# A change to a kernel

A Trainium2 kernel in raw Bass. Each change is traced through the code before it is run; then its result is given, and at the end why.

## The inputs

From the reference program:

~~~python
D_MODEL = 2048
BATCH = 1
SEQ = 512
DEPTH = 1
DEC_BATCH = 8
DEC_SEQ = 4
PAST_LEN = 4096
PAGE_SIZE = 128
HEAD_DIM = 128
N_META = 16
H_ATT = D_MODEL // 256
H_CONV = D_MODEL // 512
H_MLSTM = D_MODEL // 512
D_ATT = H_ATT * HEAD_DIM
D_CONV = H_CONV * HEAD_DIM
D_MLSTM = H_MLSTM * HEAD_DIM
D_MIX = D_ATT + D_CONV + D_MLSTM
CONV_WIDTH = 3
D_FF = 4 * D_MODEL
Q_BLOCK = 128
CHUNK = 128
D_IN = 3 * D_ATT + 3 * D_CONV + 4 * D_MLSTM + 2 * H_MLSTM
ALPHA = (2 * DEPTH) ** 0.25
BETA_INIT = (8 * DEPTH) ** -0.25
SB_SCALE = HEAD_DIM ** -0.5
SB_BIAS_INIT = -6.0
MLSTM_K_SCALE = HEAD_DIM ** -0.5
LN_EPS = 1e-5
RMS_EPS = 1e-6
kernel_name = 'hymba_sb_conv_mlstm_step'
_drawn_inputs = setup_inputs
def setup_inputs(seed: int = 0) -> dict:
    key = jax.random.key(seed)
    ks = jax.random.split(key, 23)
    f32 = jnp.float32
    n_pages = PAST_LEN // PAGE_SIZE
    n_phys = (DEC_BATCH * n_pages * 5) // 4
    def nrm(k, shape, scale=1.0):
        return jax.random.normal(k, shape, f32) * scale
    page_table = jax.random.permutation(ks[4], n_phys)[: DEC_BATCH * n_pages]
    page_table = page_table.reshape(DEC_BATCH, n_pages).astype(jnp.int32)
    return {
        'x_prompt': nrm(ks[0], (BATCH, SEQ, D_MODEL)),
        'x_sample': nrm(ks[1], (DEC_BATCH, DEC_SEQ, D_MODEL)),
        'cache_k': nrm(ks[2], (DEPTH, n_phys, PAGE_SIZE, H_ATT, HEAD_DIM)),
        'cache_v': nrm(ks[3], (DEPTH, n_phys, PAGE_SIZE, H_ATT, HEAD_DIM)),
        'page_table': page_table,
        'state_conv': nrm(ks[5], (DEPTH, DEC_BATCH, CONV_WIDTH - 1, D_CONV)),
        'state_C': nrm(ks[6], (DEPTH, DEC_BATCH, H_MLSTM, HEAD_DIM, HEAD_DIM), 0.1),
        'state_n': nrm(ks[7], (DEPTH, DEC_BATCH, H_MLSTM, HEAD_DIM), 0.1),
        'state_m': nrm(ks[8], (DEPTH, DEC_BATCH, H_MLSTM)),
        'meta_tokens': nrm(ks[9], (N_META, D_MODEL)),
        'w_in': nrm(ks[10], (DEPTH, D_MODEL, D_IN), D_MODEL ** -0.5),
        'sb_bias': SB_BIAS_INIT + nrm(ks[22], (DEPTH, H_ATT), 0.1),
        'conv_w': nrm(ks[11], (DEPTH, CONV_WIDTH, D_CONV), CONV_WIDTH ** -0.5),
        'b_i': nrm(ks[12], (DEPTH, H_MLSTM), 0.1),
        'b_f': 3.0 + nrm(ks[13], (DEPTH, H_MLSTM), 0.5),
        'g_mix': 1.0 + nrm(ks[14], (DEPTH, D_MIX), 0.05),
        'w_out': nrm(ks[15], (DEPTH, D_MIX, D_MODEL), BETA_INIT * D_MIX ** -0.5),
        'ln1_g': 1.0 + nrm(ks[16], (DEPTH, D_MODEL), 0.05),
        'ln1_b': nrm(ks[17], (DEPTH, D_MODEL), 0.02),
        'w_up': nrm(ks[18], (DEPTH, D_MODEL, D_FF), D_MODEL ** -0.5),
        'w_down': nrm(ks[19], (DEPTH, D_FF, D_MODEL), BETA_INIT * D_FF ** -0.5),
        'ln2_g': 1.0 + nrm(ks[20], (DEPTH, D_MODEL), 0.05),
        'ln2_b': nrm(ks[21], (DEPTH, D_MODEL), 0.02),
    }
def setup_inputs(seed=0):
    import zlib
    import numpy as np
    out = dict(_drawn_inputs(seed))
    spreads = {}
    factors = {'ln1_b': 2.687, 'ln2_b': 2.772}
    for name, (base, spread) in spreads.items():
        noise = np.random.default_rng([zlib.crc32(name.encode()), seed]).standard_normal(out[name].shape)
        drawn = base * np.exp(spread * noise) if base else spread * noise
        out[name] = __import__('jax').numpy.asarray(drawn.astype(out[name].dtype))
    for name, factor in factors.items():
        out[name] = (out[name] * factor).astype(out[name].dtype)
    return out
~~~

## The kernel

This version passes the check below. Parts that the changes do not touch are left out, as marked.

~~~python
from contextlib import ExitStack
import concourse.bass as bass
from concourse import mybir
F32 = mybir.dt.float32
F32R = mybir.dt.float32r
I32 = mybir.dt.int32
ALU = mybir.AluOpType
ACT = mybir.ActivationFunctionType
P = 128
D = 2048
KT = D // P
KH = KT // 2
NMETA, SEQ = 16, 512
# ... lines 14 to 16 left out
T = TP + NS
# ... lines 18 to 20 left out
TM = T - NMETA
HALF_M = TM // 2
TT = [(t * P, P if t < 4 else TAIL) for t in range(NTT)]
# ... lines 24 to 66 left out
QCHUNK = 4 * (HA // 2)
# ... lines 68 to 100 left out
def place(u):
    return HA if u == U_GATE else u if u < HA else u + 1
def phase_project(nc, dram, keep):
# ... lines 104 to 108 left out
    with ExitStack() as ctx:
        def sb(name, shape, dt=F32):
            return ctx.enter_context(nc.sbuf_tensor("prj_" + name, shape, dt))
        def sem(name):
            keep["prj_sems"].append(nc.alloc_semaphore("prj_" + name))
# ... lines 114 to 133 left out
        def value(m, q):
            slot = value_slot(m)
# ... lines 136 to 145 left out
        G = ps("G", [P, 4, 512])
        S = ps("S", [P, 2, 512])
# ... lines 148 to 166 left out
        def ending(k):
            return [u for u in range(NUNIT) if unit_chunks(u) - 1 in chunks_of(k)]
        def is_stored(eng, u):
            eng.wait_ge(stored[place(u) % STAGE], 16 * (place(u) // STAGE + 1))
        w_in = dram["w_in"][0].rearrange("(k p) n -> p k n", p=P)
        def load_w(eng, n):
            if n >= RAW:
                eng.wait_ge(lo_done, n - RAW + 1)
            if gate_chunk(n):
                k0 = 8 * (n - QCHUNK)
# ... lines 177 to 320 left out
        def _(pe):
# ... lines 322 to 348 left out
            def chunk(n):
                pe.wait_ge(lo_done, n + 1)
# ... lines 351 to 355 left out
                else:
                    p, part = pair_and_part(n)
                    for j in range(2):
                        if part == 0 and p > 0:
                            pe.wait_ge(evac_done, place(U_GATE) + 1 if 2 * p == HA else place(2 * (p - 1) + j) + 1)
# ... lines 361 to 433 left out
        def _(ac):
# ... lines 435 to 450 left out
            def evac(u):
# ... lines 452 to 455 left out
                at = half_columns(u, 0).start
                banks = G[:, 2 * (u % 2):2 * (u % 2) + 2, 0:(T - at) // 2]
# ... lines 458 to 543 left out
        def _(dv):
# ... lines 545 to 549 left out
            def low(n):
                dv.wait_ge(hi_done, n + 1)
                V.tensor_tensor(wl[n % WH][:, :, :], raw[n % RAW][:, :, :], wh[n % WH][:, :, :].bitcast(F32),
                                ALU.subtract).then_inc(lo_done, 1)
            low(0)
            for n in range(XT):
# ... lines 556 to 558 left out
                V.tensor_tensor(xl[:, 4 * g:4 * g + 4, t0:t0 + r], BANKS[n % 8][:, 0:4 * r].rearrange("p (k r) -> p k r", k=4),
                                xh[:, 4 * g:4 * g + 4, t0:t0 + r].bitcast(F32), ALU.subtract).then_inc(xl_done, 1)
# ... lines 561 to 644 left out
def phase_mix(nc, dram, keep, rest):
# ... lines 646 to 648 left out
    with ExitStack() as ctx:
# ... lines 650 to 704 left out
        G = [ps(f"G{i}", [P, 2, 512]) for i in range(2)]
# ... lines 706 to 782 left out
        def _(pe):
# ... lines 784 to 870 left out
            def similar(m, k):
                q_T, k_T, v_T, o_T = mls[m % 2]
                k0, kr = TT[k]
# ... lines 874 to 884 left out
            def gather(m):
# ... lines 886 to 889 left out
                for t, (t0, r) in enumerate(TT):
                    if t < 4:
                        for k in range(t + 1):
                            k0 = TT[k][0]
                            mm(N[t], ws[k][:, t0 - k0:t0 - k0 + P], v[:, k, :], start=(k == 0), stop=(k == t))
                    else:
                        mm(N[4][0:TAIL, :], ws[4][0:TAIL, :], v[0:TAIL, 4, :], start=True, stop=False)
                        for k in range(4):
                            k0 = TT[k][0]
# ... lines 899 to 1111 left out
        def _(dv):
# ... lines 1113 to 1173 left out
            def arguments(m):
                for n, k in enumerate(ML_ORDER):
                    k0, kr = TT[k]
# ... lines 1177 to 1179 left out
            def weights(m, n):
                k = ML_ORDER[n]
                k0, kr = TT[k]
# ... lines 1183 to 1258 left out
            V.tensor_tensor(rs_lo[:, :], rs, rs_hi[:, :].bitcast(F32), ALU.subtract).then_inc(rs_done, 1)
# ... lines 1260 to 1330 left out
def phase_out(nc, dram, keep, big):
# ... lines 1332 to 1334 left out
    with ExitStack() as ctx:
# ... lines 1336 to 1354 left out
        G = big["G"]
# ... lines 1356 to 1368 left out
        def _(sp):
            w_out = dram["w_out"][0].rearrange("(k p) n -> p k n", p=P)
            w_up = dram["w_up"][0].rearrange("(k p) n -> p k n", p=P)
            def load_w(n):
                src, u = (w_out, n % KT) if n < NPASS else (w_up, n - NPASS)
                for i, ks in enumerate(HALF_K):
                    sp.wait_ge(lo_done, 2 * (n - 2) + i + 1)
                    sp.dma_start(raw[n % 2][:, ks, :], src[:, ks, u * P:(u + 1) * P]).then_inc(raw_full[n % 2], 16)
            def load_x(j):
                c, u = divmod(j, KT)
                if j >= 2:
                    sp.wait_ge(y_done, j - 1)
                at = NMETA + c * HALF_M
# ... lines 1382 to 1397 left out
        def _(po):
            G_ = nc.gpsimd
            G_.memset(eps[:, 1:2], LN_EPS).then_inc(consts, 1)
            for c, cols in enumerate(HALVES):
                for n in range(KT - 1):
                    po.wait_ge(y_done, KT * c + n + 1)
# ... lines 1404 to 1412 left out
        def _(pe):
# ... lines 1414 to 1418 left out
            def unit(j):
                c = j // KT
                pe.wait_ge(lo_done, 2 * (j + 1))
                if j >= 2:
                    pe.wait_ge(y_done, j - 1)
# ... lines 1424 to 1439 left out
            def mean(c):
# ... lines 1441 to 1443 left out
                pe.wait_ge(y_done, KT * (c + 1))
# ... lines 1445 to 1450 left out
            pe.wait_ge(lo_done, 2)
# ... lines 1452 to 1468 left out
            for m in range(2):
                pe.wait_ge(lo_done, 2 * (NPASS + m + 1))
# ... lines 1471 to 1556 left out
        def _(dv):
            V = nc.vector
            step = Chain(dv, dve)
            def split_part(n, i):
                dv.wait_ge(hi_done, 2 * n + i + 1)
                V.tensor_tensor(pieces_l[n % 2][i], raw[n % 2][:, HALF_K[i], :], pieces_h[n % 2][i].bitcast(F32), ALU.subtract)\
                    .then_inc(lo_done, 1)
# ... lines 1564 to 1566 left out
            def low(n, k, c):
                dv.wait_ge(hh_done, n + 1)
                V.tensor_tensor(cell(xl, k, c), hT[:, k, HALVES[c]], cell(xh, k, c).bitcast(F32), ALU.subtract).then_inc(hl_done, 1)
            def residual(j):
# ... lines 1571 to 1575 left out
                V.scalar_tensor_tensor(out, xr[j % 2][:, 1, :], ALPHA, out, ALU.mult, ALU.add).then_inc(y_done, 1)
            def from_centre(n, c):
# ... lines 1578 to 1580 left out
                dv.wait_ge(y_done, KT * c + n + 1)
# ... lines 1582 to 1589 left out
            def off_centre(c):
                off, mean = centre[:, HALVES[c]], shift[:, HALVES[c]]
                dv.wait_ge(shift_done, 2 * c + 2)
                V.tensor_tensor(off, mean, off, ALU.subtract).then_inc(stat_done, 1)
# ... lines 1594 to 1611 left out
            dv.sem_inc(lo_done, 2)
# ... lines 1613 to 1616 left out
            for j in range(NPASS - 1):
                c, u = divmod(j, KT)
                residual(j)
                if j == 0:
                    dv.wait_ge(stat_done, 1)
                    dv.wait_ge(sd1_done, 1)
                    V.tensor_tensor(root_lo[:, :], rs[:, HALVES[1]], root_hi[:, :].bitcast(F32), ALU.subtract).then_inc(stat_done, 1)
# ... lines 1624 to 1669 left out
            V.tensor_tensor(ring_l[0], raw[0][:, HALF_K[0], :], ring_h[0].bitcast(F32), ALU.subtract).then_inc(lo_done, 1)
CH = 6
NBLK = DFF // (2 * P)
NUP = NBLK - 2
NCHK = NUP // CH
NPAIR = KT // 2
def phase_ff(nc, dram, keep, big):
    xh, xl, raw, ring_h, ring_l, y, G = (big[x] for x in ("xh", "xl", "raw", "ring_h", "ring_l", "y", "G"))
    ident, base, region = keep["ident"], keep["base"], big["at"]
    FB = 2
    RING = 3
# ... lines 1681 to 1687 stand in the diff
    W = HALF_M
# ... lines 1689 to 1695 stand in the diff
        th = ctx.enter_context(nc.sbuf_tensor("ff_th", [P, 3, KH, W], F32R))
        tl = ctx.enter_context(nc.sbuf_tensor("ff_tl", [P, 3, KH, W], F32R))
        uh = ctx.enter_context(nc.sbuf_tensor("ff_uh", [P, FB, TM], F32R))
        ul = ctx.enter_context(nc.sbuf_tensor("ff_ul", [P, FB, TM], F32R))
        u2 = keep["small"][:, 0:FB * TM].rearrange("p (a n) -> p a n", a=FB)
        HI = [xh[:, i, :, :] for i in range(4)] + [th[:, i, :, :] for i in range(3)]
# ... lines 1702 to 1707 left out
        def over(name, shape, at, dt=F32):
            return nc.alloc_sbuf_tensor_at("ff_" + name, shape, dt, offset=at)
        XCOMBO = 4 * KH * W
        U_AT = region + 14 * XCOMBO
        SUMS = ("T1", "T3", "T2", "T4")
        COMBOS = 7
        PLACE = (6, 4, 3, 2, 0, 1, 5)
        made = [base[:, KT * T - 4 * W:KT * T + 4 * W], over("made1", [P, 8 * W], U_AT)[:, :]]
        split = [[base[:, (2 * i + j) * COMBOS * W:(2 * i + j + 1) * COMBOS * W] for j in range(2)] for i in range(2)]
# ... lines 1717 to 1725 stand in the diff
        ident_a, select, part_sum, mv, mv_s, eps = (
            over(x, [P, n], spare_at + 8 * D + 16 * WIDE + 4 * at)[:, :]
            for x, n, at in (("ident_a", P, 0), ("select", P, P), ("part_sum", 96, 2 * P), ("mv", 8, 3 * P), ("mv_s", 8, 3 * P + 8), ("eps", 1, 3 * P + 16)))
        stats, stats_s = (over(x, [P, 4, 6], spare_at + 8 * D + 16 * WIDE + 4 * at) for x, at in (("stats", 3 * P + 32), ("stats_s", 3 * P + 64)))
        uh_end, ul_end = (over(f"u{x}_end", [P, FB, TM], spare_at + 26624 + 4 * i * FB * TM, F32R)[:, :, :] for i, x in enumerate("hl"))
        out = [over(f"out{t}", [P, D], after_at + 4 * t * D)[:, :] for t in range(NT)]
        fourth_h, fourth_l = (over(f"fourth_{i}", [P, KH, P], region + 4 * SLOT + 4 * i * KH * P, F32R)[:, :, :] for i in range(2))
        X = [[G[2 * i + d // 2][:, d % 2, :] for d in range(DOWN)] for i in range(2)]
        SAMPLE = MEAN = X[1][3]
        QUARTERS = [slice(WIDE * d, WIDE * (d + 1)) for d in range(DOWN)]
# ... lines 1736 to 1745 left out
        five_full = [sem(f"five_full{i}") for i in range(5)]
        spilled = [sem(f"spilled{i}") for i in range(2)]
        win_in = [sem(f"win_in{i}") for i in range(COMBOS)]
        y_in = [sem(f"y_in{i}") for i in range(2)]
        (hi_done, lo_done, up_done, sum_done, copied, added, relu_done, positive, uh_done, low_done, down_ps, y_done, turned,
         sums_made, combo_hi, combo_lo, y_out, small_in, sample_ps, end_act, end_dve, end_pool, dve, stored) = (
            sem(x) for x in ("hi_done lo_done up_done sum_done copied added relu_done positive uh_done low_done down_ps y_done turned "
                             "sums_made combo_hi combo_lo y_out small_in sample_ps end_act end_dve end_pool dve stored".split()))
        block = ctx.enter_context(nc.Block())
        HALVES = [slice(0, HALF_M), slice(HALF_M, TM)]
        NSUM, NLOW = 16, 17
        FIRST_ADDS = KT
        def part(slot, kp):
            h, c = divmod(slot, 2)
# ... lines 1760 to 1764 left out
        def last_raw(d):
            return flat(Q[LAST_FREE[d]]).rearrange("p (k n) -> p k n", k=FB)
        def tokens(t):
            return slice(P * t, P * (t + 1))
        def base_of(g):
            return FIRST + UP * g
        def product_at(g, n):
            return DOWN + UP * g + n + 1
# ... lines 1773 to 1786 stand in the diff
            return g + 2
        def half_of(b):
            return (b + 1) % 2
        def block_u(b, k, c):
            at = 4 + 2 * (1 - k) + c
            return made[half_of(b)][:, at * W:(at + 1) * W]
# ... lines 1793 to 1796 left out
        def sum_of(b, name):
            at = SUMS.index(name)
            return made[half_of(b)][:, at * W:(at + 1) * W]
        def combos(b):
            return made[half_of(b)][:, 0:COMBOS * W]
        def banks_of(g):
            return [G[2 * (g % 2) + i // 2][:, i % 2, 0:W] for i in range(4)]
        def y_adds(v):
            return FIRST_ADDS + 7 * v
        u2_end = made[half_of(LAST_BLK)][:, 4 * W:8 * W].rearrange("p (a n) -> p a n", a=FB)
        @block.sync
        def _(sp):
            w_up = dram["w_up"][0].rearrange("(k p) n -> p k n", p=P)
            w_down = dram["w_down"][0].rearrange("(b p) n -> p b n", p=P)
            w_pairs = dram["w_down"][0].rearrange("(b h p) n -> p h b n", h=2, p=P)
            def load_up(q, b):
                sp.dma_start(Q[q], w_up[:, KH * (q % 2):KH * (q % 2) + KH, (FB * b + q // 2) * P:(FB * b + q // 2 + 1) * P])\
                    .then_inc(raw_full[q], 16)
            def load_down(q, b, t):
                sp.dma_start(flat(Q[q]).rearrange("p (k n) -> p k n", k=FB), w_down[:, FB * b:FB * (b + 1), t * P:(t + 4) * P])\
                    .then_inc(raw_full[q], 16)
            def load_role(g, role):
                if g < NUP:
# ... lines 1820 to 1828 stand in the diff
                sp.wait_ge(combo_lo, b)
# ... lines 1830 to 1854 stand in the diff
            for d in range(DOWN):
                sp.wait_ge(lo_done, DOWN + d + 1)
                load_role(0, BY_FREE[d])
            sp.wait_ge(y_done, FIRST_ADDS)
            sp.dma_start(dram["y_scratch"], y).then_inc(y_out, 16)
            for g in range(NUP - 1):
                sp.wait_ge(lo_done, base_of(g) + 5)
                load_role(g + 1, 0)
                sp.wait_ge(sum_done, sums_of(g) + 4)
                load_role(g + 1, 3)
                sp.wait_ge(lo_done, base_of(g) + 6)
                load_role(g + 1, 2)
                sp.wait_ge(lo_done, base_of(g) + 7)
# ... lines 1868 to 1926 stand in the diff
                        sp.dma_start(out_all, every_partition(dram[name], D)).then_inc(small_in, 16)
                        for d in range(DOWN):
                            piece = dram[name][:, QUARTERS[d]]
                            sp.dma_start(out_rows[NS * d:NS * (d + 1), :], bass.AP(piece.tensor, piece.offset, [[0, NS], [1, WIDE]]))\
# ... lines 1931 to 1937 stand in the diff
            for d in range(DOWN):
                sp.dma_start(ys[:, QUARTERS[d]], out_s[NS * d:NS * (d + 1), :]).then_inc(stored, 16)
            for t in range(NT - 1):
                sp.wait_ge(end_pool, POOL_AT[f"out {t}"])
                sp.dma_start(yp[tokens(t), :], out[t]).then_inc(stored, 16)
# ... lines 1943 to 1952 left out
        def _(pe):
# ... lines 1954 to 1958 left out
            def up_plain():
                for n, q in enumerate(BY_FREE):
                    pe.wait_ge(lo_done, n + 1)
# ... lines 1962 to 1968 left out
                    last.then_inc(up_done, 1)
            def down_first():
                for d in range(DOWN):
                    n = DOWN + d
                    pe.wait_ge(lo_done, n + 1)
# ... lines 1974 to 1976 left out
                    for i in range(4):
                        t = 4 * d + i
                        if t >= 2:
                            pe.wait_ge(y_done, t - 1)
# ... lines 1981 to 1985 left out
            def seven(g):
                banks, wide = banks_of(g), g < NUP
                v = g - NUP
                for n, (role, x) in enumerate(PRODUCTS):
                    pe.wait_ge(lo_done, base_of(g) + n + 1)
                    if n == 0:
                        if g == 0:
                            pe.wait_ge(copied, 4)
                        elif g == 1:
                            pe.wait_ge(y_done, FIRST_ADDS)
                        elif g < NUP + 2:
                            pe.wait_ge(added, 3 * (g - 1))
                            pe.wait_ge(copied, 4 + 4 * (g - 1))
                        else:
                            pe.wait_ge(y_done, y_adds(v - 1))
                    elif wide and n in (3, 5, 6):
                        pe.wait_ge(copied, 4 + 4 * g + {3: 1, 5: 3, 6: 4}[n])
                    elif n in (3, 5, 6):
                        pe.wait_ge(y_done, y_adds(v) + {3: 1, 5: 4, 6: 5}[n])
                    if wide:
                        hi, lo, nk = HI[x], LO[x], KH
                    else:
                        chunk, p = divmod(v, NPAIR)
                        if p == 0:
                            pe.wait_ge(win_in[n], 32 * (chunk + 1))
                        at = 2 * COMBOS * chunk + 2 * n
                        hi, lo = (window[:, AT_SLOT[(at + j) % NSLOTS], :, :] for j in range(2))
                        nk = CH
                    w_hi, w_lo = ring(ring_h, base_of(g) + n, wide), ring(ring_l, base_of(g) + n, wide)
                    for k in range(nk):
                        last = third(banks[BANK_OF[n]], w_hi[:, k, :], w_lo[:, k, :], hi[:, k, :], lo[:, k, :],
                                     n in OPENS and k == 0, k == nk - 1, onto=n not in OPENS)
                    last.then_inc(up_done, 1)
            def samples():
                pe.wait_ge(relu_done, NBLK)
                for d in range(DOWN):
                    pe.wait_ge(raw_full[LAST_FREE[d]], 16 * NBLK)
                pe.wait_ge(y_done, y_adds(NVISIT))
# ... lines 2024 to 2033 left out
            def down_last(base):
                samples()
                pe.wait_ge(combo_lo, LAST_BLK)
                slots = [(ring_h[(base + d) % RING], ring_l[(base + d) % RING]) for d in range(RING)] + [(fourth_h, fourth_l)]
                for t in range(NT):
                    if t >= 2:
                        pe.wait_ge(end_act, ACT_AT[f"norm {t - 2}"])
                    for d in range(DOWN):
                        if t == 0:
                            pe.wait_ge(lo_done, base + d + 1)
# ... lines 2044 to 2064 left out
            for g in range(NGRP):
                seven(g)
            down_last(base_of(NGRP))
        @block.scalar
        def _(ac):
            A = nc.scalar.activation
            def high(n, src, wide=True):
                if n >= FIRST + RING:
                    ac.wait_ge(up_done, n - FIRST - RING + DOWN + 1)
                elif n >= DOWN + RING:
                    ac.wait_ge(down_ps, 4 * (n - DOWN - RING + 1))
                elif n >= RING:
                    ac.wait_ge(up_done, n - RING + 1)
# ... lines 2078 to 2080 left out
            def turn_high(x, temp, kp, sums):
                ac.wait_ge(sum_done, sums)
# ... lines 2083 to 2086 left out
            for n in range(1, 3):
                high(n, Q[BY_FREE[n]])
            ac.wait_ge(relu_done, 1)
            A(uh[:, :, :], u2, ACT.Copy).then_inc(uh_done, 1)
            for kp in range(4):
# ... lines 2092 to 2098 left out
                high(n, Q[BY_FREE[n % 4]])
            ac.wait_ge(up_done, DOWN)
# ... lines 2101 to 2103 left out
            high(7, Q[BY_FREE[3]])
# ... lines 2105 to 2107 left out
            def high_of(g, n):
                if n in (0, 1, 2):
                    ac.wait_ge(*weights_in(g, PRODUCTS[n][0]))
                else:
                    ac.wait_ge(sum_done, sums_of(g) + {3: 2, 4: 3, 5: 1, 6: 4}[n])
                high(base_of(g) + n, weights_of(g, PRODUCTS[n][0]), g < NUP)
            def copy(out, bank, g, n):
                ac.wait_ge(up_done, product_at(g, n))
                A(out, bank, ACT.Copy).then_inc(copied, 1)
            def next_high(g, n):
                if g + 1 < NGRP:
                    high_of(g + 1, n)
                else:
                    ac.wait_ge(raw_full[LAST_FREE[n]], 16 * NBLK)
                    high(base_of(NGRP) + n, Q[LAST_FREE[n]])
# ... lines 2123 to 2126 left out
                A(whole_u(b), whole_u(b), ACT.Square).then_inc(relu_done, 1)
            def combos_high(b):
                i = half_of(b)
                ac.wait_ge(sums_made, 4 * b)
                if b <= 2:
                    ac.wait_ge(y_out, 16)
# ... lines 2133 to 2161 stand in the diff
                    ac.wait_ge(up_done, product_at(NGRP - NPAIR - 1, 6))
# ... lines 2163 to 2168 stand in the diff
            A(fourth_h, Q[LAST_FREE[3]], ACT.Copy).then_inc(hi_done, 1)
            A(ident_a, ident[:, :], ACT.Copy, scale=ALPHA).then_inc(end_act, 1)
            ac.wait_ge(end_pool, POOL_AT["part_sum"])
            some = part_sum[:, 64:96]
            A(select.rearrange("p (a n) -> p a n", a=4), bass.AP(some.tensor, some.offset, [some.ap[0], [0, 4], some.ap[1]]),
              ACT.Copy, scale=0.25).then_inc(end_act, 1)
# ... lines 2175 to 2201 left out
        def _(dv):
            V = nc.vector
            def low(n, src, wide=True):
                dv.wait_ge(hi_done, n + 1)
                V.tensor_tensor(ring(ring_l, n, wide), src, ring(ring_h, n, wide).bitcast(F32), ALU.subtract).then_inc(lo_done, 1)
            def relu_square(x):
                V.scalar_tensor_tensor(x, x, 0.0, x, ALU.max, ALU.mult).then_inc(relu_done, 1)
            def add_first(t):
                dv.wait_ge(down_ps, t + 1)
                out = two(y[:, first_tile(t), :])
                V.scalar_tensor_tensor(out, G[2 + t % 2][:, :, 0:HALF_M], 1.0 / ALPHA, out, ALU.mult, ALU.add).then_inc(y_done, 1)
            def combine(out, in0, in1, op):
                V.tensor_tensor(out, in0, in1, op).then_inc(sum_done, 1)
            def accumulate(out, in1):
                V.tensor_tensor(out, out, in1, ALU.add).then_inc(added, 1)
            def turn_low(x, temp, kp, n):
                dv.wait_ge(turned, n)
                V.tensor_tensor(pair(LO, x, kp), temp, pair(HI, x, kp).bitcast(F32), ALU.subtract).then_inc(low_done, 1)
            def first_turn(kp):
                dv.wait_ge(low_done, 12 + kp)
                combine(two(u2[:, kp % 2, :]), part(1, kp), part(0, kp), ALU.subtract)
            def first_low(kp):
                turn_low(T1, two(u2[:, kp % 2, :]), kp, 13 + kp)
            def low_of(g, n):
                low(base_of(g) + n, weights_of(g, PRODUCTS[n][0]), g < NUP)
            def next_low(g, n):
                if g + 1 < NGRP:
# ... lines 2229 to 2238 stand in the diff
            def first_sum(g):
                dv.wait_ge(sum_done, sums_of(g) + 2)
                combine(weights_of(g, 0), weights_of(g, 0), weights_of(g, 3), ALU.add)
            def fourth_sum(g):
                combine(weights_of(g, 1), weights_of(g, 1), weights_of(g, 3), ALU.subtract)
            dv.sem_inc(lo_done, 1)
            dv.wait_ge(copied, 2)
            relu_square(u2)
            low(1, Q[BY_FREE[1]])
            dv.wait_ge(uh_done, 1)
            V.tensor_tensor(ul[:, :, :], u2, uh[:, :, :].bitcast(F32), ALU.subtract).then_inc(low_done, 1)
            low(2, Q[BY_FREE[2]])
            for kp in range(4):
# ... lines 2252 to 2255 left out
                combine(a, part(3, kp), part(1, kp), ALU.subtract)
                dv.wait_ge(sum_done, 3 * kp + 1)
                if kp > 0:
                    dv.wait_ge(low_done, 3 * kp + 1)
                combine(b, a, part(0, kp), ALU.add)
                turn_low(T3, a, kp, 3 * kp + 1)
                dv.wait_ge(low_done, 3 * kp + 2)
                combine(a, part(2, kp), b, ALU.subtract)
# ... lines 2264 to 2267 left out
                if kp < 3:
                    low(3 + kp, Q[BY_FREE[(3 + kp) % 4]])
            first_turn(0)
            first_turn(1)
            low(6, Q[BY_FREE[2]])
# ... lines 2273 to 2282 left out
            low(7, Q[BY_FREE[3]])
# ... lines 2284 to 2288 left out
            low_of(0, 0)
            for t in (9, 10, 11, 12):
                add_first(t)
            low_of(0, 1)
            for t in (13, 14, 15):
                add_first(t)
            def last_add(g):
# ... lines 2296 to 2321 stand in the diff
                V.scalar_tensor_tensor(out, src, 1.0 / ALPHA, out, ALU.mult, ALU.add).then_inc(y_done, 1)
            def last_to_y(g):
                v = g - NUP
                dv.wait_ge(up_done, product_at(g, 6))
                dv.wait_ge(y_done, y_adds(v) + 4)
                to_y(y[:, 2 * (v % NPAIR), HALVES[1]], banks_of(g)[2])
            for v in range(NVISIT):
# ... lines 2329 to 2353 stand in the diff
                if v == NVISIT - NPAIR + 1:
# ... lines 2355 to 2360 stand in the diff
                next_low(g, 1)
            last_to_y(NGRP - 1)
            base_n = base_of(NGRP)
            low(base_n + 2, Q[LAST_FREE[2]])
            dv.wait_ge(hi_done, base_n + 4)
            V.tensor_tensor(fourth_l, Q[LAST_FREE[3]], fourth_h.bitcast(F32), ALU.subtract).then_inc(lo_done, 1)
            step = Chain(dv, dve)
            def statistics(t, banks):
                for d in banks:
# ... lines 2370 to 2390 left out
            step(V.tensor_tensor(mv_s[:, 2:3], mv_s[:, 0:1], MEAN[:, 0:1], ALU.subtract))
# ... lines 2392 to 2420 left out
        def _(po):
# ... lines 2422 to 2424 left out
            for b in range(1, NUP + 1):
                po.wait_ge(relu_done, b + 1)
                if b == 1:
                    po.wait_ge(y_out, 16)
                elif b > 2:
                    po.wait_ge(combo_lo, b - 2)
                made_sum(sum_of(b, "T3"), block_u(b, 1, 1), block_u(b, 0, 1), ALU.subtract)
                made_sum(sum_of(b, "T1"), block_u(b, 0, 1), block_u(b, 0, 0), ALU.subtract)
                po.wait_ge(sums_made, 4 * b - 3)
                made_sum(sum_of(b, "T2"), sum_of(b, "T3"), block_u(b, 0, 0), ALU.add)
                po.wait_ge(sums_made, 4 * b - 1)
                made_sum(sum_of(b, "T4"), block_u(b, 1, 0), sum_of(b, "T2"), ALU.subtract)
            po.wait_ge(up_done, product_at(NGRP - NPAIR - 1, 6))
# ... lines 2438 to 2450 left out
def phase_mlp(nc, dram, keep):
    with ExitStack() as ctx:
# ... lines 2453 to 2459 left out
        for n in ("xh", "xl"):
            big[n] = ctx.enter_context(nc.sbuf_tensor("big_" + n, [P, 4, KH, HALF_M], F32R))
        big["G"] = [ctx.enter_context(nc.psum_tensor(f"big_G{i}", [P, 2, 512], F32)) for i in range(4)]
# ... lines 2463 to 2500 left out
def kernel(**inputs):
# ... lines 2502 to 2505 left out
    arrays, dram = {}, {}
# ... lines 2507 to 2509 left out
        dram[name] = nc.dram_tensor("in_" + name, a.shape, mybir.dt.from_np(a.dtype), kind="ExternalInput").ap()
    for name, shape in _OUTS:
        dram[name] = nc.dram_tensor("out_" + name, shape, F32, kind="ExternalOutput").ap()
# ... lines 2513 to 2515 left out
    dram["y_scratch"] = nc.dram_tensor("y_scratch", (P, KT, TM), F32, kind="Internal").ap()
    dram["u_scratch"] = nc.dram_tensor("u_scratch", (NCHK, 2, 7, P, CH, HALF_M), F32, kind="Internal").ap()
# ... lines 2518 to 2520 left out
~~~

## The check

Each version is built for the chip and then run in the instruction-level simulator with its race detector on. The run must end, and the outputs must be finite and agree with the reference within bounds. A version can fail by a data race, a semaphore race, a deadlock, NaN or inf, wrong values, a read of memory that it has not written, or a refusal by the build. The simulator fills memory that was never written with NaN and refuses most reads of bytes that still belong to an earlier tile. The race detector takes semaphore waits and drains, with what follows from them, as order. Queue order serves between TensorE's matmuls and transposes, except in the row-tile case below; on another engine it does not order a compute instruction's write after an earlier compute instruction's read, whatever the distance. It also counts as data races, when nothing orders them, two engines on one PSUM bank and 32-partition quadrant, reads included; two matmuls from different row tiles of one tiling mode into one bank and quadrant; and two Pool instructions in which different Q7 cores both read or both write the same 16 partitions, the cores being counted from each operand's start partition. A wait on an engine's compute instruction covers its earlier compute instructions. Most reads of SBUF or PSUM bytes last written under another tensor's name are refused, padding included.

## Change 1, to the kernel above

~~~diff
--- before.py
+++ after.py
@@ -1681,7 +1681,7 @@
     UP, DOWN = 7, 4
     FIRST = 2 * DOWN
     BY_FREE = (0, 2, 1, 3)
-    LAST_FREE = (0, 3, 1, 2)
+    LAST_FREE = (3, 2, 0, 1)
     NVISIT = NPAIR * NCHK
     NGRP = NUP + NVISIT
     LAST_BLK = NBLK - 1
@@ -1689,7 +1689,6 @@
     Q = [raw[i // 2][:, KH * (i % 2):KH * (i % 2) + KH, :] for i in range(4)]
     all_raw = keep["raw"][:, :, :, :].rearrange("p a k n -> p (a k n)")
     FIVE = [all_raw[:, CH * P * j:CH * P * (j + 1)].rearrange("p (k n) -> p k n", k=CH) for j in range(5)]
-    IN_ORDER = (0, 1, 3, 2)
     with ExitStack() as ctx:
         def sem(name):
             return ctx.enter_context(nc.semaphore("ff_" + name))
@@ -1717,9 +1716,8 @@
         SLOT = 4 * CH * W
         NSLOTS = 20
         window = over("window", [P, NSLOTS, CH, W], region, F32R)
-        BEFORE = ([(0, 0), (3, 1), (8, 1), (11, 3), (1, 4), (2, 4), (6, 4), (7, 4), (18, 7), (19, 7)]
-                  + [(14, 3), (15, 3), (12, 5), (13, 5), (16, 5), (17, 5)] + [(4, 6), (5, 6), (9, 6), (10, 6)])
-        AT_SLOT = [s for s, n in BEFORE]
+        AT_SLOT = (0, 3, 8, 11, 14, 15, 1, 2, 6, 7, 18, 19, 12, 13, 16, 17, 4, 5, 9, 10)
+        FREED_BY = {0: (0,), 1: (1, 2), 3: (3, 4, 5), 4: (6, 7, 8, 9), 5: (10, 11, 12, 13)}
         spare_at, after_at = region + 12 * SLOT, region + 6 * SLOT
         gain, offset = (over(f"vec{i}", [P, D], spare_at + 4 * i * D)[:, :] for i in range(2))
         gain_s, offset_s, rows, out_s = (over(f"sample{i}", [P, WIDE], spare_at + 8 * D + 4 * i * WIDE)[:, :] for i in range(4))
@@ -1773,14 +1771,15 @@
         def sums_of(g):
             return NSUM + 4 * g
         def five_at(g, role):
-            return 4 * (g - NUP) + IN_ORDER.index(role)
+            v = g - NUP
+            return divmod(2 * v + role, 3)[::-1] if role < 2 else (role + 1, v)
         def weights_of(g, role):
-            return Q[role] if g < NUP else FIVE[five_at(g, role) % 5]
+            return Q[role] if g < NUP else FIVE[five_at(g, role)[0]]
         def weights_in(g, role):
             if g < NUP:
                 return raw_full[role], 16 * (g + 2)
-            m = five_at(g, role)
-            return five_full[m % 5], 16 * (m // 5 + 1)
+            place, times = five_at(g, role)
+            return five_full[place], 16 * (times + 1)
         def ring(x, n, wide):
             return x[n % RING] if wide else x[n % RING][:, 0:CH, :]
         def block_of(g):
@@ -1820,9 +1819,9 @@
                     load_up(role, block_of(g))
                     return
                 chunk, p = divmod(g - NUP, NPAIR)
-                k0, m = 1 + CH * chunk, five_at(g, role)
-                sp.dma_start(FIVE[m % 5], w_pairs[:, role % 2, k0:k0 + CH, (2 * p + role // 2) * P:(2 * p + role // 2 + 1) * P])\
-                    .then_inc(five_full[m % 5], 16)
+                k0, place = 1 + CH * chunk, five_at(g, role)[0]
+                sp.dma_start(FIVE[place], w_pairs[:, role % 2, k0:k0 + CH, (2 * p + role // 2) * P:(2 * p + role // 2 + 1) * P])\
+                    .then_inc(five_full[place], 16)
             def spill(b):
                 i = half_of(b)
                 chunk, k = divmod(b - 1, CH)
@@ -1830,25 +1829,10 @@
                 for j in range(2):
                     sp.dma_start(dram["u_scratch"][chunk, j, :, :, k, :].rearrange("c p t -> p c t"),
                                  split[i][j].rearrange("p (c t) -> p c t", c=COMBOS)).then_inc(spilled[i], 16)
-            def fill_window(chunk, n, j):
-                at = 2 * COMBOS * chunk + 2 * n + j
-                slot = AT_SLOT[at % NSLOTS]
-                if at < NSLOTS:
-                    before = BEFORE[at][1]
-                    if before == 7:
-                        sp.wait_ge(combo_lo, NUP)
-                        sp.wait_ge(up_done, product_at(NUP - 1, 2))
-                    else:
-                        sp.wait_ge(up_done, product_at(NUP - 1, before))
-                else:
-                    was, m = divmod(at - NSLOTS, 2 * COMBOS)
-                    sp.wait_ge(up_done, product_at(NUP + NPAIR * was + NPAIR - 1, m // 2))
-                sp.dma_start(window[:, slot, :, :].bitcast(F32), dram["u_scratch"][chunk, j, PLACE[n]]).then_inc(win_in[n], 16)
-            def refill_y(i):
-                tiles = slice(0, 6) if i == 0 else slice(6, KT)
-                sp.wait_ge(y_out, 16)
-                sp.wait_ge(spilled[i], 16 * NUP)
-                sp.dma_start(y[:, tiles, :], dram["y_scratch"][:, tiles, :]).then_inc(y_in[i], 16)
+            def refill_y(p):
+                if p >= 2:
+                    sp.wait_ge(y_done, y_adds(p - 2) + 1)
+                sp.dma_start(y[:, 2 * p:2 * p + 2, :], dram["y_scratch"][:, 2 * p:2 * p + 2, :]).then_inc(y_in[p % 2], 16)
             for d in range(DOWN):
                 sp.wait_ge(lo_done, d + 1)
                 load_down(BY_FREE[d], 0, first_tile(4 * d))
@@ -1868,59 +1852,32 @@
                 load_role(g + 1, 1)
                 spill(g + 1)
             g = NUP - 1
-            refill_y(0)
-            for m in range(3):
-                fill_window(0, m // 2, m % 2)
             sp.wait_ge(lo_done, base_of(g) + 5)
             load_role(g + 1, 0)
-            for m in range(3, 5):
-                fill_window(0, m // 2, m % 2)
+            sp.wait_ge(sum_done, sums_of(g) + 4)
+            load_role(g + 1, 3)
             sp.wait_ge(lo_done, base_of(g) + 6)
             load_role(g + 1, 2)
+            sp.wait_ge(y_out, 16)
+            sp.wait_ge(spilled[0], 16 * NUP)
+            refill_y(0)
             sp.wait_ge(lo_done, base_of(g) + 7)
             load_role(g + 1, 1)
-            load_role(g + 1, 3)
-            for m in range(5, 8):
-                fill_window(0, m // 2, m % 2)
             spill(g + 1)
-            for m in range(8, 14):
-                fill_window(0, m // 2, m % 2)
             refill_y(1)
-            def load_next(g, role):
-                v = g - NUP
-                if role == 0 and v == 0:
-                    sp.wait_ge(sum_done, sums_of(g - 1) + 4)
-                elif role == 0:
-                    sp.wait_ge(lo_done, base_of(g - 1) + 6)
-                elif role == 1:
-                    sp.wait_ge(lo_done, base_of(g) + 5)
-                elif role == 2:
-                    sp.wait_ge(sum_done, sums_of(g) + 4)
-                else:
-                    sp.wait_ge(lo_done, base_of(g) + 7)
-                load_role(g + 1, role)
+            sp.wait_ge(spilled[1], 16 * NUP)
             for v in range(NVISIT - 1):
                 g = NUP + v
-                chunk, p = divmod(v, NPAIR)
-                load_next(g, 0)
-                if p < NPAIR - 1 or chunk == NCHK - 1:
-                    load_next(g, 1)
-                    load_next(g, 2)
-                    load_next(g, 3)
-                    if chunk < NCHK - 1 and 1 <= p <= 6:
-                        fill_window(chunk + 1, (p - 1) // 2, (p - 1) % 2)
-                else:
-                    for j in range(2):
-                        fill_window(chunk + 1, 3, j)
-                    for j in range(2):
-                        fill_window(chunk + 1, 4, j)
-                    load_next(g, 1)
-                    for j in range(2):
-                        fill_window(chunk + 1, 5, j)
-                    load_next(g, 2)
-                    for j in range(2):
-                        fill_window(chunk + 1, 6, j)
-                    load_next(g, 3)
+                sp.wait_ge(lo_done, base_of(g - 1) + 7)
+                load_role(g + 1, 0)
+                sp.wait_ge(lo_done, base_of(g) + 5)
+                load_role(g + 1, 1)
+                sp.wait_ge(sum_done, sums_of(g) + 4)
+                load_role(g + 1, 3)
+                sp.wait_ge(lo_done, base_of(g) + 6)
+                load_role(g + 1, 2)
+                if v < NPAIR - 2:
+                    refill_y(v + 2)
                 if v == NVISIT - NPAIR + 1:
                     sp.wait_ge(up_done, product_at(NGRP - NPAIR - 1, 6))
                     for out_all, out_rows, name in ((gain, gain_s, "ln2_g"), (offset, offset_s, "ln2_b")):
@@ -1931,7 +1888,7 @@
                                 .then_inc(small_in, 16)
             for d, ready in enumerate((5, 6, 7, 7)):
                 sp.wait_ge(lo_done, base_of(NGRP - 1) + ready)
-                sp.wait_ge(sum_done, sums_of(NGRP - 1) + 4 if d == 3 else sums_of(NGRP - 1))
+                sp.wait_ge(sum_done, sums_of(NGRP - 1) + 4)
                 load_down(LAST_FREE[d], LAST_BLK, 4 * d)
             yp, ys = dram["y_prompt"][0], dram["y_sample"].rearrange("b q d -> (b q) d")
             sp.wait_ge(end_dve, DVE_AT["out s"])
@@ -2133,29 +2090,66 @@
                 else:
                     ac.wait_ge(spilled[i], 32 * ((b - 1) // 2))
                 A(split[i][0].bitcast(F32R), combos(b), ACT.Copy).then_inc(combo_hi, 1)
+            def fill_window(chunk, n, j):
+                at = 2 * COMBOS * chunk + 2 * n + j
+                ac.dma_start(window[:, AT_SLOT[at % NSLOTS], :, :].bitcast(F32), dram["u_scratch"][chunk, j, PLACE[n]])\
+                    .then_inc(win_in[n], 16)
+            def first_window(product):
+                ac.wait_ge(up_done, product_at(NUP - 1, product))
+                if product == 0:
+                    for i in range(2):
+                        ac.wait_ge(spilled[i], 32 * CH // 2)
+                if product == 5:
+                    ac.wait_ge(combo_lo, NUP)
+                for at in FREED_BY[product]:
+                    fill_window(0, at // 2, at % 2)
             for n in range(3):
                 high_of(0, n)
             for g in range(NUP):
                 b, banks = block_of(g), banks_of(g)
+                ending = g == NUP - 1
                 high_of(g, 3)
+                if ending:
+                    first_window(0)
                 if b > 2:
                     ac.wait_ge(combo_lo, b - 2)
                 copy(block_u(b, 0, 0), banks[0], g, 0)
                 high_of(g, 4)
+                if ending:
+                    first_window(1)
                 if g > 0:
                     square(b - 1)
                 high_of(g, 5)
                 copy(block_u(b, 1, 0), banks[3], g, 2)
                 copy(block_u(b, 0, 1), banks[0], g, 3)
+                if ending:
+                    first_window(3)
                 high_of(g, 6)
+                copy(block_u(b, 1, 1), banks[2], g, 4)
+                if ending:
+                    first_window(4)
+                next_high(g, 0)
                 combos_high(b - 1)
-                copy(block_u(b, 1, 1), banks[2], g, 4)
-                for n in range(3):
-                    next_high(g, n)
+                next_high(g, 1)
+                if ending:
+                    first_window(5)
+                next_high(g, 2)
             for v in range(NVISIT):
                 g = NUP + v
+                chunk, p = divmod(v, NPAIR)
+                more = chunk < NCHK - 1
+                if more and p == 3:
+                    for i in range(2):
+                        ac.wait_ge(spilled[i], 32 * (CH // 2) * (chunk + 2))
+                    ac.wait_ge(up_done, product_at(g - NPAIR + 4, 6) if chunk > 0 else product_at(NUP - 1, 6))
                 for n in (3, 4):
                     high_of(g, n)
+                    if more and p == NPAIR - 1:
+                        for j in range(2):
+                            fill_window(chunk + 1, n, j)
+                if more and 3 <= p < 6:
+                    for j in range(2):
+                        fill_window(chunk + 1, p - 3, j)
                 if v == 0:
                     square(LAST_BLK)
                 if v == NVISIT - NPAIR + 1:
@@ -2163,6 +2157,9 @@
                     A(uh_end, u2_end, ACT.Copy).then_inc(combo_hi, 1)
                 for n in (5, 6):
                     high_of(g, n)
+                    if more and p == NPAIR - 1:
+                        for j in range(2):
+                            fill_window(chunk + 1, n, j)
                 for n in range(3):
                     next_high(g, n)
             ac.wait_ge(raw_full[LAST_FREE[3]], 16 * NBLK)
@@ -2229,10 +2226,11 @@
                     low_of(g + 1, n)
                 else:
                     low(base_of(NGRP) + n, Q[LAST_FREE[n]])
-            def third_and_second(g):
-                low_of(g, 2)
-                dv.wait_ge(*weights_in(g, 2))
-                combine(weights_of(g, 2), weights_of(g, 0), weights_of(g, 2), ALU.subtract)
+            def second_sum(g):
+                if g < NGRP:
+                    dv.wait_ge(*weights_in(g, 2))
+                    combine(weights_of(g, 2), weights_of(g, 0), weights_of(g, 2), ALU.subtract)
+            def third_sum(g):
                 dv.wait_ge(sum_done, sums_of(g) + 1)
                 dv.wait_ge(lo_done, base_of(g) + 3)
                 combine(weights_of(g, 3), weights_of(g, 3), weights_of(g, 2), ALU.subtract)
@@ -2296,26 +2294,29 @@
                 dv.wait_ge(up_done, product_at(g, 6))
                 dv.wait_ge(copied, 4 + 4 * g + 3)
                 accumulate(block_u(block_of(g), 0, 1), banks_of(g)[2])
+            second_sum(0)
             for g in range(NUP):
                 b, banks = block_of(g), banks_of(g)
+                low_of(g, 2)
+                third_sum(g)
                 if g > 0:
                     last_add(g - 1)
-                third_and_second(g)
                 low_of(g, 3)
+                first_sum(g)
+                fourth_sum(g)
                 dv.wait_ge(up_done, product_at(g, 1))
                 dv.wait_ge(copied, 4 + 4 * g + 1)
                 accumulate(block_u(b, 0, 0), banks[1])
-                first_sum(g)
                 low_of(g, 4)
-                fourth_sum(g)
                 low_of(g, 5)
                 low_of(g, 6)
+                next_low(g, 0)
                 dv.wait_ge(combo_hi, b - 1)
                 V.tensor_tensor(split[half_of(b - 1)][1].bitcast(F32R), combos(b - 1), split[half_of(b - 1)][0], ALU.subtract).then_inc(combo_lo, 1)
-                next_low(g, 0)
                 dv.wait_ge(up_done, product_at(g, 5))
                 dv.wait_ge(copied, 4 + 4 * g + 4)
                 accumulate(second_tile(b), twice(banks[0]))
+                second_sum(g + 1)
                 next_low(g, 1)
             last_add(NUP - 1)
             def to_y(out, src):
@@ -2329,25 +2330,26 @@
                 g = NUP + v
                 p, banks = v % NPAIR, banks_of(g)
                 left, right = 2 * p, 2 * p + 1
+                low_of(g, 2)
+                third_sum(g)
                 if v > 0:
                     last_to_y(g - 1)
-                third_and_second(g)
                 if v < NPAIR:
-                    dv.wait_ge(y_in[0 if p < 3 else 1], 16)
+                    dv.wait_ge(y_in[p % 2], 16 * (p // 2 + 1))
                 dv.wait_ge(up_done, product_at(g, 0))
                 to_y(y[:, left, HALVES[0]], banks[0])
                 low_of(g, 3)
+                first_sum(g)
+                fourth_sum(g)
                 dv.wait_ge(up_done, product_at(g, 1))
                 dv.wait_ge(y_done, y_adds(v) + 1)
                 to_y(y[:, left, HALVES[0]], banks[1])
-                first_sum(g)
+                low_of(g, 4)
                 dv.wait_ge(up_done, product_at(g, 2))
                 to_y(y[:, right, HALVES[0]], banks[3])
-                low_of(g, 4)
-                fourth_sum(g)
+                low_of(g, 5)
                 dv.wait_ge(up_done, product_at(g, 3))
                 to_y(y[:, left, HALVES[1]], banks[0])
-                low_of(g, 5)
                 low_of(g, 6)
                 dv.wait_ge(up_done, product_at(g, 4))
                 to_y(y[:, right, HALVES[1]], banks[2])
@@ -2355,6 +2357,7 @@
                     dv.wait_ge(combo_hi, LAST_BLK)
                     V.tensor_tensor(ul_end, u2_end, uh_end.bitcast(F32), ALU.subtract).then_inc(combo_lo, 1)
                 next_low(g, 0)
+                second_sum(g + 1)
                 dv.wait_ge(up_done, product_at(g, 5))
                 dv.wait_ge(y_done, y_adds(v) + 5)
                 to_y(two(y[:, right, :]), twice(banks[0]))
~~~

### Trace

1. The hunks in order.
- `LAST_FREE` becomes (3, 2, 0, 1): which Q quarter each last down load uses.
- `IN_ORDER` is dropped.
- `BEFORE` goes. `AT_SLOT` is written out in a new order, and `FREED_BY` is added.
- `five_at` now returns (place, times). `weights_of`, `weights_in` and `load_role` follow it through `FIVE` and `five_full`.
- SP loses `fill_window`. `refill_y` now moves two tiles per call, alternating `y_in[p % 2]`.
- SP's tail and visit loop have new load orders and waits. The last loads all wait `sum_done` +4.
- ACT gains `fill_window` and `first_window`, with fills placed in the groups and visits. Highs and copies are reordered.
- DVE splits `third_and_second`. `second_sum(g + 1)` moves into group g, and adds and lows are reordered.

2. Constants. DFF is 8192, so NBLK=32, NUP=30, NCHK=5, NPAIR=8, NVISIT=40, NGRP=70. T is 560, TM 544, W 272. SLOT = 4*6*272 = 6528 bytes.

3. Places. Is any `FIVE` slice overwritten early? Roles 0 and 1 take place (2v+role)%3; role 2 takes 3 and role 3 takes 4. At v=0, role 0 of g+1 goes to place 2, elements 1536..2304, across Q1 and Q2. `sp.wait_ge(lo_done, base_of(g - 1) + 7)` covers both quarters. In general that load replaces index 2v-1, which is role 1 of the previous visit, last read by product 6. Role 1 of g+1 replaces index 2v, role 0 of g, last read by product 4, and the wait is lo_done +5. Role 3 waits sum +4 after lo +5, and role 2 waits lo +6. For v=39 the places are 0, 1, 3 and 4. The last loads go to Q3 after +5 and sum +4, Q2 after +6, and Q0 and Q1 after +7. All are free by then, and the counts 16*(times+1) match.

4. Sums. `second_sum(g + 1)` waits for role 2 and reads role 0, which the preceding `next_low(g, 0)` has seen if product 0 takes role 0 (`PRODUCTS` is left out). `third_sum` waits sum +1 and lo +3, `first_sum` waits sum +2, and `fourth_sum` follows it. Can it hang? SP issues role 2 of g+1 after lo +6, and DVE has already issued lows 5 and 6 before asking. No cycle.

5. y refill. Pair p>=2 waits `y_adds(p - 2) + 1`, an add that comes after DVE's wait on the same `y_in`. Each semaphore thus has one load in flight, and DVE waits 16*(p//2+1). Pairs 0 and 1 touch tiles 0..3. The old code let tiles 0..5 go on `spilled[0]` alone, and the new code waits `spilled[1]` before pair 2. This closes.

6. ACT in group 29. `first_window(5)` waits combo_lo 30. DVE reaches that after `next_low(g, 0)` and combo_hi 30, and both ACT sources stand earlier (`next_high(g, 0)`, `combos_high(b - 1)`). Product 5 needs copied +3, also earlier. No deadlock.

7. First fill slots. `FREED_BY` gives 0→slot 0; 1→3, 8; 3→11, 14, 15; 4→1, 2, 6, 7; 5→18, 19, 12, 13. The old table gave products 0; 1; 3; 4; 7 (combo_lo 30 and product 2) and 5 for these slots, so each wait is at least as late. The first fills are ordered.

8. Later fills. For n>=3 the slot last held (chunk, n-3). In visit p=7, `high_of(g, n)` waits through `high` for product_at(g, n-3), because base+n-FIRST-RING+DOWN+1 equals that. For n<3 the previous occupant is product n+4 of chunk-1, and the p=3 wait is `product_at(g - NPAIR + 4, 6)`, the last group of that chunk. For chunk 0 it is product_at(29, 6). The spilled thresholds 192..480 give six blocks per chunk. These close.

9. Does anything else depend on the order of `AT_SLOT`? The kept line is `spare_at, after_at = region + 12 * SLOT, region + 6 * SLOT`. The `vec0` and `vec1` tensors (gain and offset, 8192 bytes each) sit at spare_at, followed by the sample rows. They are loaded while chunk 4 is still being multiplied: at v = 40-8+1 = 33, SP waits `product_at(NGRP - NPAIR - 1, 6)`, which is the end of chunk 3 only.
Chunk 4 uses at = 56..69, that is indices 16..19 and 0..9. The old order gave slots 4, 5, 9, 10, 0, 3, 8, 11, 1, 2, 6, 7, 18, 19, so 12..17 were free and contiguous: exactly the spare area. The new order gives 4, 5, 9, 10, 0, 3, 8, 11, 14, 15, 1, 2, 6, 7. Slots 14 and 15 are live and 18 and 19 are free.

10. In bytes from spare_at, slot 14 is 13056..19584 and slot 15 is 19584..26112. `vec1` occupies 8192..16384, so 13056..16384 overlap slot 14. The sample tensors start at 16384 and also fall in slots 14 and 15. at=64, 65 are chunk 4's n=4, j=0 and 1: the high and low operands of product 4 in every group 62..69.

11. Could an order still save it? At v=33 (g=63) SP has waited lo_done base_of(63)+6. That low follows a high which waited product (63, 2). Product (63, 4) and those of groups 64..69 are not covered by it, and PE waits only `win_in[4]` at p=0 and never `small_in` before product 4. So the SP DMA into `vec1` and PE's reads of window slots 14 and 15 have no order between them. A PE read after the write would also see bytes of another tensor's name, and wrong numbers.

12. Weighing. Places, sums, refill and fill timings close, apart from the left-out `PRODUCTS`. The permuted slot list moves live chunk-4 operands into the region lent to gain and offset. The conflict is unordered on every schedule and appears at v=33. The refused read of foreign bytes has the same root and could compete with it; wrong values would come later. The forecast is a data race between SP's ln2 loads and PE's reads of the window.

Verdict before the run: it fails with a data race (chance of passing: 4 in 100).

### Result

The version failed with a data race.

~~~text
RaceCondition: Single-core race (core 0)
WRITE(ff_part_sum_20677) without proper synchronization with prior op WRITE(ff_window_20668) that updates ff_win_in4 to 160, but this WRITE only waited on ff_win_in4 >= 128 since its last clear or decrement (80 increments before that are not counted). The prior op is SDMA packets on HWDGE queue of Activation (qActDynamicHW) engines 0,1,2,3,4,5,6,7,8,9,10,11,12,13,14,15 (#221 on engine 0).
Prior Instruction I-34868 : ACT DMACopy out=[dt.float32@ff_window_20668_set+24480:[[32640, 128], [1, 1632]]] in=[dt.float32@u_scratch_set+13160448:[[1632, 128], [1, 1632]]] queue=qActDynamicHW mode=Copy oob_is_err=True cce_op=AluOpType.bypass single_packet=False ant_dge_precooked=True  update:S[ff_win_in4]+=16
Current Instruction I-38116 :  PL TensorTensor out=[dt.float32@ff_part_sum_20677_set:[[96, 128], [1, 32]]] in=[dt.float32@ident_set:[[128, 128], [1, 32]], dt.float32@ident_set+32:[[128, 128], [1, 32]]] op=AluOpType.add  update:S[ff_end_pool]++1
~~~

## Trying a fix

Steps 9 to 11 found this fault: `ff_window` offset 24480 times 4 bytes is slot 15, chunk 4, n=4, j=1 (`ff_win_in4` 160). Pool's `ff_part_sum`, at 25600 bytes past `spare_at`, hits it first. Indices 10..15 must own slots 12..17 again, with `FREED_BY` renumbered.

~~~diff
--- before.py
+++ after.py
@@ -1717,6 +1717,6 @@
         NSLOTS = 20
         window = over("window", [P, NSLOTS, CH, W], region, F32R)
-        AT_SLOT = (0, 3, 8, 11, 14, 15, 1, 2, 6, 7, 18, 19, 12, 13, 16, 17, 4, 5, 9, 10)
-        FREED_BY = {0: (0,), 1: (1, 2), 3: (3, 4, 5), 4: (6, 7, 8, 9), 5: (10, 11, 12, 13)}
+        AT_SLOT = (0, 3, 8, 11, 1, 2, 6, 7, 18, 19, 14, 15, 12, 13, 16, 17, 4, 5, 9, 10)
+        FREED_BY = {0: (0,), 1: (1, 2), 3: (3, 10, 11), 4: (4, 5, 6, 7), 5: (8, 9, 12, 13)}
         spare_at, after_at = region + 12 * SLOT, region + 6 * SLOT
         gain, offset = (over(f"vec{i}", [P, D], spare_at + 4 * i * D)[:, :] for i in range(2))
~~~

Chunk 4 takes indices 16..19 and 0..9, which then leave slots 12..17 free; their last tenants belong to chunk 3, whose last product the borrowers await. Every first fill keeps the wait its slot had, all fourteen are still issued, and later reuse goes by index, not by slot number. The remaining risk is a second fault in the moved loads, sums or copies that this race hid, above all where left-out lines such as `PRODUCTS` decide; the printed waits close, so a pass is likely. Chance of passing: 84 in 100.

The patched version passed the check.

The run confirms that the race is gone and that no other fault hid behind it in the simulator; the patched version was not run on a chip. The patch cures the fault, since the lent slots are free again. It gives up the first fills' product order: indices 10 and 11 are issued before 4 and 5, and 8 and 9 move to `first_window(5)`. All other hunks stay.

## Why change 1 failed

The rule is that window bytes lent to another tensor must have no use left that the borrower does not wait for. Among the borrowers at `spare_at`, SP's ln2 loads and Pool's `part_sum` wait for the end of chunk 3 and not for that of chunk 4, so chunk 4 must not use their bytes. It follows from `spare_at = region + 12 * SLOT` and `product_at(NGRP - NPAIR - 1, 6)`. The old `AT_SLOT` protected these lines by giving slots 12..17 to indices 10..15, which chunk 4 does not use. A chip would be harmed: by the code, live operands of product 4 share bytes with the tail's tensors.

The trace in hindsight. Steps 9 to 11 decided it, and they hold. The pair named there, SP's load of `vec1` against PE's reads, is a further conflict from the same overlap; the trace did not look at Pool's `part_sum` against ACT's fill. The last-reader claims of step 3, and step 4's condition that product 0 takes role 0, lean on the left-out `PRODUCTS`. The patched version keeps the new places, sums and refill of y, and it passed, so those doubts are settled for the simulator only.

To carry over. When a change permutes the slots of a rotating buffer, recompute which slots the last round leaves free, and compare them in bytes with every tensor overlaid at a fixed offset while that round still runs.
